# A change to a kernel

A Trainium2 kernel in Tile for eight cores. Each change is traced through the code before it is run; then its result is given, and at the end why.

## The inputs

From the reference program:

~~~python
D_MODEL = 2048
BATCH = 1
SEQ = 256
DEPTH = 2
HEAD_DIM = 128
N_HEADS = D_MODEL // HEAD_DIM
H_DIFF = N_HEADS // 4
H_FOX = (N_HEADS - H_DIFF) // 2
H_DIL = N_HEADS - H_FOX - H_DIFF
DIFF_QK_DIM = HEAD_DIM // 2
DIFF_V_DIM = HEAD_DIM
DIL_PATTERNS = ((128, 1), (512, 4), (2048, 16))
Q_BLOCK = 128
NUM_BUCKETS = 32
MAX_DISTANCE = 2048
D_FF = 4 * D_MODEL
N_MOD = 6
RMS_EPS = 1e-6
FOX_QKV = 3 * H_FOX * HEAD_DIM
DIL_QKV = 3 * H_DIL * HEAD_DIM
DIFF_QK = 4 * H_DIFF * DIFF_QK_DIM
DIFF_V = H_DIFF * DIFF_V_DIM
P_IN = FOX_QKV + H_FOX + DIL_QKV + DIFF_QK + DIFF_V
SPLIT_IDX = [FOX_QKV, FOX_QKV + H_FOX, FOX_QKV + H_FOX + DIL_QKV, FOX_QKV + H_FOX + DIL_QKV + DIFF_QK]
kernel_name = "hybrid_fox_dilated_diff_adaln"
_drawn_inputs = setup_float32
def setup_float32(seed: int = 0) -> dict:
    key = jax.random.key(0)
    ks = jax.random.split(key, 18)
    f32 = jnp.float32
    nrm = lambda k, shape, s: jax.random.normal(k, shape, f32) * s
    return {
        "x": nrm(ks[0], (BATCH, SEQ, D_MODEL), 1.0),
        "c": nrm(ks[1], (BATCH, D_MODEL), 1.0),
        "w_ada": nrm(ks[2], (DEPTH, D_MODEL, N_MOD * D_MODEL), 0.5 * D_MODEL ** -0.5),
        "b_ada": nrm(ks[3], (DEPTH, N_MOD * D_MODEL), 0.02),
        "norm1_g": 1.0 + nrm(ks[4], (DEPTH, D_MODEL), 0.05),
        "w_in": nrm(ks[5], (DEPTH, D_MODEL, P_IN), D_MODEL ** -0.5),
        "b_forget": 2.0 + nrm(ks[6], (DEPTH, H_FOX), 0.5),
        "lambda_q1": nrm(ks[7], (DEPTH, DIFF_QK_DIM), 0.1),
        "lambda_k1": nrm(ks[8], (DEPTH, DIFF_QK_DIM), 0.1),
        "lambda_q2": nrm(ks[9], (DEPTH, DIFF_QK_DIM), 0.1),
        "lambda_k2": nrm(ks[10], (DEPTH, DIFF_QK_DIM), 0.1),
        "diff_subln_g": 1.0 + nrm(ks[11], (DEPTH, DIFF_V_DIM), 0.05),
        "w_out": nrm(ks[12], (DEPTH, D_MODEL, D_MODEL), D_MODEL ** -0.5),
        "norm2_g": 1.0 + nrm(ks[13], (DEPTH, D_MODEL), 0.05),
        "w_mlp1": nrm(ks[14], (DEPTH, D_MODEL, D_FF), D_MODEL ** -0.5),
        "w_mlp2": nrm(ks[15], (DEPTH, D_FF, D_MODEL), D_FF ** -0.5),
        "rel_table": nrm(ks[16], (NUM_BUCKETS, H_DIL + H_DIFF), 0.5),
        "final_norm_g": 1.0 + nrm(ks[17], (D_MODEL,), 0.05),
    }
def setup_float32(seed=0):
    import zlib
    import numpy as np
    out = dict(_drawn_inputs(seed))
    spreads = {}
    factors = {'lambda_q1': 3.587,
     'lambda_k1': 5.643,
     'lambda_q2': 8.0,
     'lambda_k2': 7.144,
     'diff_subln_g': 4.45}
    for name, (base, spread) in spreads.items():
        noise = np.random.default_rng([zlib.crc32(name.encode()), seed]).standard_normal(out[name].shape)
        drawn = base * np.exp(spread * noise) if base else spread * noise
        out[name] = __import__('jax').numpy.asarray(drawn.astype(out[name].dtype))
    for name, factor in factors.items():
        out[name] = (out[name] * factor).astype(out[name].dtype)
    return out
def setup_inputs():
    return {k: jnp.asarray(v).astype(jnp.bfloat16) for k, v in setup_float32(0).items()}
~~~

## The kernel

This version passes the check below. Parts that the changes do not touch are left out, as marked.

~~~python
import math
import numpy as np
import ml_dtypes
import concourse.bass as bass
from concourse import mybir
BF = mybir.dt.bfloat16
F32 = mybir.dt.float32
ALU = mybir.AluOpType
ACT = mybir.ActivationFunctionType
AX = mybir.AxisListType
GROUPS = [list(range(8))]
D = 2048
EPS = 1e-6
NEG = -1.0e30
LAM_INIT = [0.8 - 0.6 * math.exp(-0.3 * l) for l in range(2)]
def input_shard_spec():
    m = ("core_a", "core_b", "hbm")
    return {
        "x": (None, None, m),
        "norm1_g": (None, m),
        "norm2_g": (None, m),
        "final_norm_g": (m,),
        "w_out": (None, None, m),
        "w_mlp1": (None, None, m),
        "w_mlp2": (None, m, None),
    }
def _bucket(dist):
    n = np.maximum(dist, 0)
    nf = np.maximum(n, 1).astype(np.float32)
    large = 16 + (np.log(nf / np.float32(16)) / np.float32(math.log(128.0)) * np.float32(16)).astype(np.int32)
    return np.where(n < 16, n, np.minimum(large, 31))
def _onehot():
    dist = np.arange(384) - 127
    e = np.zeros((35, 384), np.float32)
    ok = dist >= 0
    b = _bucket(dist)
    for j in range(384):
        if ok[j]:
            e[b[j], j] = 1.0
    c = ok * ((dist <= 128).astype(int) + (dist % 4 == 0) + (dist % 16 == 0))
    lc = np.where(c > 0, np.log(np.maximum(c, 1)), NEG)
    hi = lc.astype(ml_dtypes.bfloat16)
    lo = np.where(c > 0, lc - hi.astype(np.float64), 0.0)
    e[32] = hi.astype(np.float32)
    e[33] = lo
    e[34] = np.where(ok, 0.0, NEG)
    return np.ascontiguousarray(e[:, ::-1]).astype(ml_dtypes.bfloat16)
def _core_table():
    t = np.zeros((8, 128, 40), np.float32)
    for r in range(8):
        fox, dil, diff = r < 3, 3 <= r < 6, r >= 6
        if diff:
            t[r, :64, 0] = 64 ** -0.5
            t[r, 64:, 1] = 64 ** -0.5
            t[r, :, 2] = -0.5
            t[r, :, 3] = 1.0
        else:
            t[r, :, 0] = 128 ** -0.5
            t[r, :, 4] = 1.0
        for s in range(2):
            if fox:
                t[r, :, 5 + s * 6 + 2 * r + s] = 1.0
            else:
                t[r, :32, 17 + s * 10 + 2 * r - 6 + s] = 1.0
            if dil:
                t[r, 32:34, 17 + s * 10] = 1.0
            else:
                t[r, 34, 17 + s * 10] = 1.0
    return t
def kernel(tc, ins, outs):
    nc = tc.nc
    V, A, T, S = nc.vector, nc.scalar, nc.tensor, nc.sync
    ident_np = np.eye(128, dtype=np.float32)
    tri_np = np.triu(np.ones((128, 128), np.float32))
    pair = np.concatenate([ident_np, tri_np, ident_np[::-1]], axis=1).astype(ml_dtypes.bfloat16).view(np.float32)
    c_cst = nc.inline_tensor(
        np.concatenate([np.broadcast_to(pair, (8, 128, 192)), _core_table()], axis=2).copy(), name="c_cst"
    )
    c_hot = nc.inline_tensor(_onehot(), name="c_hot")
    loads = []
    depth = [4]
    def load(out, in_):
        d = S.dma_start(out, in_)
        if len(loads) >= depth[0]:
            tc.add_manual_dep(
                d.ins, loads[-depth[0]].ins.name,
                mybir.DependencyInfo(mybir.DependencyClass.Sync, mybir.DependencyReason.DATA),
                reason="bounded queue",
            )
        loads.append(d)
    with tc.sbuf_pool(name="sb", bufs=1) as P, tc.sbuf_pool(name="wk", bufs=2) as WK, tc.psum_pool(
        name="ps", bufs=1
    ) as PS:
        wout = {0: P.tile([128, 16, 256], BF, name="wout0", tag="wout")}
        for q in range(2):
            src = ins["w_out"][0].rearrange("(k p) n -> p k n", p=128)[:, 4 * q:4 * q + 4, :]
            load(wout[0][:, 4 * q:4 * q + 4, :], src)
        pid = S.partition_id()
        apid = A.partition_id()
        cst = P.tile([128, 232], F32, name="cst")
        hot = P.tile([35, 384], BF, name="hot")
        rows = P.tile([14, 256], BF, name="rows")
        rows2 = P.tile([5, 256], BF, name="rows2")
        crow = P.tile([16, 128], BF, name="crow")
        relx = P.tile([35, 10], BF, name="relx")
        bfg = P.tile([128, 12], BF, name="bfg")
        lamr = P.tile([1, 4, 128], BF, name="lamr")
        xin = P.tile([128, 2, 256], BF, name="xin")
        A.preload_act_table_set("natural_log_exp_and_others")
        V.memset(relx[:], 1.0)
        V.memset(rows2[:], 0.0)
        A.dma_start(crow[:], ins["c"][0, :].rearrange("(k p) -> k p", p=128))
        A.dma_start(relx[0:32, :], ins["rel_table"][:, :])
        A.dma_start(hot[:], c_hot[:, :])
        A.dma_start(cst[:], c_cst[bass.ds(apid, 1), :, :].rearrange("o p n -> (o p) n"))
        A.dma_start(rows[0:12, :], ins["b_ada"].rearrange("l (j n) -> (l j) n", n=D)[:, bass.ds(apid * 256, 256)])
        wf = P.tile([128, 2, 2, 6], BF, name="wf")
        for l in range(2):
            A.dma_start(
                wf[:, l], ins["w_in"][l, bass.ds(apid * 256, 256), 2304:2310].rearrange("(j p) n -> p j n", p=128)
            )
        G = nc.gpsimd
        G.dma_start(rows[12:14, :], ins["norm1_g"][:, :])
        G.dma_start(xin[:], ins["x"][0].rearrange("(h p) n -> p h n", p=128))
        G.dma_start(rows2[0:2, :], ins["norm2_g"][:, :])
        G.dma_start(rows2[2:3, :], ins["final_norm_g"].rearrange("(o n) -> o n", o=1))
        G.dma_start(rows2[3:5, 0:128], ins["diff_subln_g"][:, :])
        G.dma_start(bfg[:], ins["b_forget"].rearrange("l h -> (l h)").partition_broadcast(128))
        for i, n in enumerate(("lambda_q1", "lambda_k1", "lambda_q2", "lambda_k2")):
            G.dma_start(lamr[:, i, :], ins[n].rearrange("(o l) d -> o (l d)", o=1))
        cb = cst[:, 0:192].bitcast(BF)
        ident, tri, flip = cb[:, 0:128], cb[:, 128:256], cb[:, 256:384]
        tab = cst[:, 192:232]
        identf = P.tile([128, 128], F32, name="identf")
        trix = P.tile([128, 128], BF, name="trix")
        V.tensor_copy(identf[:], ident)
        V.tensor_scalar(trix[:], tri, 1.0, None, ALU.subtract)
        ones = P.tile([128, 128], F32, name="ones")
        onesb = P.tile([128, 128], BF, name="onesb")
        oned = P.tile([128, 128], BF, name="oned")
        epst = P.tile([128, 1], F32, name="epst")
        onet = P.tile([128, 1], F32, name="onet")
        V.memset(ones[:], 1.0)
        V.memset(onesb[:], 1.0)
        V.memset(oned[:], 1.0 / 128)
        V.memset(epst[:], EPS)
        V.memset(onet[:], 1.0)
        wada = {}
        def load_ada(l, j):
            w = P.tile([128, 16, 256], BF, name=f"wada{l}_{j}", tag="wada", bufs=4)
            src = ins["w_ada"][l].rearrange("(k p) n -> p k n", p=128)
            for q in range(4):
                load(w[:, 4 * q:4 * q + 4, :], src[:, 4 * q:4 * q + 4, bass.ds(pid * 256 + j * D, 256)])
            wada[l, j] = w
        r3 = S.snap((pid * 11) >> 5)
        r6 = S.snap((pid + 2) >> 3)
        why = "follows from the core index being in range(8)"
        def within(v, hi):
            return nc.s_assert_within(v, 0, hi, skip_runtime_bounds_check_because=why)
        r3 = within(r3, 2)
        r6 = within(r6, 1)
        qb = within(S.snap(pid * 256 + r3 * 1542 - r6 * 6), 4870)
        kb = within(S.snap(qb + 768 - r6 * 256), 5382)
        vb = within(S.snap(qb + 1536 - r6 * 512), 5894)
        win = {}
        def forget_columns(l):
            V.tensor_copy(
                win[l][:, :, 768:774].rearrange("p (r j) n -> p r j n", j=2),
                wfg[0][:, :, l * 12:(l + 1) * 12].rearrange("p r (j n) -> p r j n", j=2),
            )
        wfg = []
        def load_win(l, extra=()):
            w = P.tile([128, 16, 774], BF, name=f"win{l}", tag="win")
            src = ins["w_in"][l].rearrange("(k p) n -> p k n", p=128)
            n = 0
            for o, base in ((512, vb), (0, qb), (256, kb)):
                depth[0] = 3 if l == 1 and o != 512 else 4
                for q in range(4):
                    load(w[:, 4 * q:4 * q + 4, o:o + 256], src[:, 4 * q:4 * q + 4, bass.ds(base, 256)])
                    n += 1
                    if n in extra:
                        extra[n]()
            depth[0] = 4
            win[l] = w
        def load_wout(l):
            first = 2 if l == 0 else 0
            if l:
                wout[l] = P.tile([128, 16, 256], BF, name=f"wout{l}", tag="wout")
            src = ins["w_out"][l].rearrange("(k p) n -> p k n", p=128)
            for q in range(first, 4):
                load(wout[l][:, 4 * q:4 * q + 4, :], src[:, 4 * q:4 * q + 4, :])
        w1 = {}
        def load_w1(l):
            src = ins["w_mlp1"][l].rearrange("(k p) n -> p k n", p=128)
            for g in range(4):
                w = P.tile([128, 16, 256], BF, name=f"w1_{l}_{g}", tag=f"w1_{g}")
                depth[0] = 3 if g == 1 else 4
                for q in range(4):
                    load(w[:, 4 * q:4 * q + 4, :], src[:, 4 * q:4 * q + 4, g * 256:(g + 1) * 256])
                w1[l, g] = w
        w2 = {}
        def load_w2(l):
            src = ins["w_mlp2"][l].rearrange("(k p) n -> p k n", p=128)
            for g in range(4):
                w = P.tile([128, 8, 512], BF, name=f"w2_{l}_{g}", tag=f"w2_{g}")
                for q in range(4):
                    load(w[:, 2 * q:2 * q + 2, :], src[:, 2 * q:2 * q + 2, g * 512:(g + 1) * 512])
                w2[l, g] = w
        def mmt(name):
            return PS.tile([128, 512], F32, name=name, tag="mm", bufs=4)
        def att(name, dt=F32):
            return PS.tile([128, 512], dt, name=name, tag="sp", bufs=2)
        def tpt(name, dt=F32):
            return PS.tile([128, 512], dt, name=name, tag="small", bufs=2)
        def small(name, dt=F32):
            return PS.tile([128, 512], dt, name=name, tag="small", bufs=2)
        def exchange(dst, src, stream, **kw):
            with tc.collective(replica_groups=GROUPS, shared_outs=[dst[:]], sems=1, stream=stream) as cc:
                inc = cc.remote_dma_broadcast_einops(dst[:], src[:], remote_sem=cc.sems[0], **kw)
                cc.wait_inc(cc.sems[0], inc, acquire=[dst[:]])
        def gather(dst, src, stream):
            exchange(dst, src, stream, repeat="R p f -> S p R f")
        def alltoall(dst, src, stream):
            exchange(dst, src, stream, rearrange="R p S f -> S p R f")
        mods = {}
        mps, latest = {}, {}
        def mod(l, j, add=True):
            ps = small(f"mod{l}_{j}")
            w = wada[l, j]
            for cc in range(2):
                for k in range(16):
                    T.matmul(
                        ps[:, cc * 32:(cc + 1) * 32], w[:, k, cc * 128:(cc + 1) * 128],
                        cT[:, k:k + 1].to_broadcast([128, 32]), start=(k == 0), stop=(k == 15),
                    )
            mps[l, j] = ps
            if add:
                mod_add(l, j)
        def mod_dve(l, j):
            w = wada[l, j]
            accs = [WK.tile([128, 256], F32, name=f"macc{l}_{j}{i}", tag=f"macc{i}", bufs=1) for i in range(2)]
            for k in range(16):
                acc = accs[k % 2]
                if k < 2:
                    i = V.tensor_scalar(acc[:], w[:, k, :], cTf[:, k:k + 1], None, ALU.mult)
                else:
                    i = V.scalar_tensor_tensor(acc[:], w[:, k, :], cTf[:, k:k + 1], acc[:], ALU.mult, ALU.add)
                tc.add_manual_dep(
                    i.ins, latest["mm"].ins.name,
                    mybir.DependencyInfo(mybir.DependencyClass.Sync, mybir.DependencyReason.DATA),
                    reason="not ahead of the chain's work",
                )
                yield accs
        def mod_sum(l, j, accs):
            acc, parts = accs[0], WK.tile([128, 2, 256], BF, name=f"mparts{l}_{j}", tag="mparts", bufs=1)
            V.tensor_tensor(acc[:], acc[:], accs[1][:], ALU.add)
            V.tensor_copy(parts[:, 0, :], acc[:])
            V.tensor_tensor(parts[:, 1, :], acc[:], parts[:, 0, :], ALU.subtract)
            ps = small(f"mod{l}_{j}")
            for cc in range(2):
                for i in range(2):
                    T.matmul(
                        ps[:, cc * 32:(cc + 1) * 32], parts[:, i, cc * 128:(cc + 1) * 128], onesb[:, 0:32],
                        start=(i == 0), stop=(i == 1),
                    )
            mps[l, j] = ps
            mod_add(l, j)
        def steps(gen, n):
            for _ in range(n):
                x = next(gen)
            return x
        def mod_add(l, j):
            m = P.tile([128, 2], F32, name=f"mods{l}_{j}")
            V.tensor_tensor(
                m[:], mps[l, j][:, 0:64].rearrange("p (c n) -> p c n", c=2)[:, :, 0], vT[:, :, l * 6 + j], ALU.add
            )
            mods[l, j] = m
        def gain(l, j, row, name):
            g = P.tile([128, 2], F32, name=name)
            V.scalar_tensor_tensor(g[:], mods[l, j][:], 1.0, vT[:, :, row], ALU.add, ALU.mult)
            return g
        def c_vector():
            tp = att("tp_c", BF)
            T.transpose(tp[:, 0:16], crow[:], ident[0:16, 0:16])
            V.tensor_copy(cT[:], tp[:, 0:16])
            V.tensor_copy(cTf[:], tp[:, 0:16])
        def small_vectors():
            tp2 = att("tp_r", BF)
            for cc in range(2):
                T.transpose(tp2[:, cc * 32:cc * 32 + 14], rows[:, cc * 128:(cc + 1) * 128], ident[0:14, 0:14])
            V.tensor_copy(vT[:, :, 0:14], tp2[:, 0:64].rearrange("p (c n) -> p c n", c=2)[:, :, 0:14])
        def more_vectors():
            tp2 = att("tp_r2", BF)
            for cc in range(2):
                T.transpose(tp2[:, cc * 32:cc * 32 + 5], rows2[:, cc * 128:(cc + 1) * 128], ident[0:5, 0:5])
            V.tensor_copy(vT[:, :, 14:17], tp2[:, 0:64].rearrange("p (c n) -> p c n", c=2)[:, :, 0:3])
            V.tensor_copy(gsub[:], tp2[:, 3:5])
        cT = P.tile([128, 16], BF, name="cT")
        cTf = P.tile([128, 16], F32, name="cTf")
        gsub = P.tile([128, 2], F32, name="gsub")
        vT = P.tile([128, 2, 17], F32, name="vT")
        xres = []
        def load_x():
            for h in range(2):
                tx = att(f"tx{h}", BF)
                for j in range(2):
                    T.transpose(tx[:, j * 128:(j + 1) * 128], xin[:, h, j * 128:(j + 1) * 128], ident)
                xr = WK.tile([128, 2, 128], F32, name=f"xres{h}", tag=f"xres{h}")
                V.tensor_copy(xr[:], tx[:, 0:256].rearrange("p (j t) -> p j t", j=2))
                xres.append(xr)
        def rel_columns():
            relp = P.tile([35, 2, 10], F32, name="relp")
            V.tensor_tensor(
                relp[:], tab[0:35, 17:37].rearrange("p (s n) -> p s n", s=2),
                relx[:].unsqueeze(1).to_broadcast([35, 2, 10]), ALU.mult,
            )
            relf = P.tile([35, 2], F32, name="relf")
            V.tensor_reduce(relf[:], relp[:], AX.X, ALU.add)
            V.tensor_copy(relb[:], relf[:])
        relb = P.tile([35, 2], BF, name="relb")
        toep = nc.dram_tensor("toeplitz", [2, 2, 384], BF)
        bias = P.tile([128, 2, 2, 256], BF, name="bias")
        bhi, blo = bias[:, :, 0, :], bias[:, :, 1, :]
        btab = P.tile([2, 2, 384], BF, name="btab")
        def bias_table():
            bp = mmt("bp")
            T.matmul(bp[0:2, 0:384], relb[:], hot[:], start=True, stop=True)
            A.copy(btab[:, 0, :], bp[0:2, 0:384])
            return bp
        def bias_low(bp):
            V.tensor_tensor(btab[:, 1, :], bp[0:2, 0:384], btab[:, 0, :], ALU.subtract)
        wr = []
        def bias_out():
            wr.append(S.dma_start(toep[:, :, :], btab[:]))
        def bias_in():
            src = bass.AP(toep, 1, [[1, 128], [768, 2], [384, 2], [1, 256]])
            d = S.dma_start(bias[:], src)
            tc.add_manual_dep(
                d.ins, wr[0].ins.name,
                mybir.DependencyInfo(mybir.DependencyClass.Sync, mybir.DependencyReason.DATA),
                reason="table written",
            )
        nlam, lam1p, gbl = [], [], []
        def lambdas():
            lp = P.tile([1, 2, 128], F32, name="lp")
            V.tensor_tensor(lp[:, 0, :], lamr[:, 0, :], lamr[:, 1, :], ALU.mult)
            V.tensor_tensor(lp[:, 1, :], lamr[:, 2, :], lamr[:, 3, :], ALU.mult)
            ls = P.tile([1, 2, 2], F32, name="ls")
            V.tensor_reduce(ls[:], lp[:].rearrange("p a (l d) -> p a l d", l=2), AX.X, ALU.add)
            le = P.tile([1, 2, 2], F32, name="le")
            A.activation(le[:], ls[:], ACT.Exp)
            lam1 = P.tile([1, 2], F32, name="lam1")
            V.tensor_tensor(lam1[:], le[:, 0, :], le[:, 1, :], ALU.subtract)
            return lam1
        def lambdas2(lam1):
            lps = small("lps")
            T.matmul(lps[:, 0:2], ones[0:1, :], lam1[:], start=True, stop=True)
            for l in range(2):
                n = P.tile([128, 1], F32, name=f"nlam{l}")
                V.scalar_tensor_tensor(n[:], lps[:, l:l + 1], LAM_INIT[l], tab[:, 3:4], ALU.add, ALU.mult)
                V.tensor_scalar(n[:], n[:], -1.0, None, ALU.mult)
                nlam.append(n)
                n1 = P.tile([128, 1], F32, name=f"lam1p{l}")
                V.tensor_scalar(n1[:], n[:], 1.0, None, ALU.add)
                lam1p.append(n1)
                g = P.tile([128, 1], F32, name=f"gbl{l}")
                V.tensor_scalar(g[:], gsub[:, l:l + 1], 1.0 - LAM_INIT[l], tab[:, 3:4], ALU.mult, ALU.mult)
                V.tensor_tensor(g[:], g[:], tab[:, 4:5], ALU.add)
                gbl.append(g)
        def new_msg(nm, h):
            return WK.tile([128, 130], F32, name=f"msg{nm}", tag=f"msg{h}")
        def scale_x(xr, G, msgf):
            msg = msgf[:].bitcast(BF)
            for j in range(2):
                V.tensor_scalar(msg[:, j * 129:j * 129 + 128], xr[:, j, :], G[:, j:j + 1], None, ALU.mult)
            return msgf
        def square_x(xr, nm, h):
            sq = WK.tile([128, 2, 128], BF, name=f"sq{nm}", tag=f"sq{h}")
            A.activation(sq[:], xr[:], ACT.Square)
            return sq
        def sum_sq(sq, out, nm):
            sp = small(f"ssq{nm}")
            for j in range(2):
                T.matmul(sp[:, 0:1], sq[:, j, :], onesb[:, 0:1], start=(j == 0), stop=(j == 1))
            V.tensor_copy(out, sp[:, 0:1])
        def post_x(msgf, sh, nm, h, after=None):
            i = V.tensor_copy(msgf[:].bitcast(BF)[:, 0:258].rearrange("p (j n) -> p j n", j=2)[:, :, 128], sh[:])
            if after is not None:
                tc.add_manual_dep(
                    i.ins, after.ins.name,
                    mybir.DependencyInfo(mybir.DependencyClass.Sync, mybir.DependencyReason.DATA),
                    reason="weights first",
                )
            dst = P.tile([128, 8, 130], F32, name=f"xg{nm}", tag=f"xg{h}")
            gather(dst, msgf, h)
            return dst
        def prepare_x(l, h, which, G):
            nm = f"{l}{which}{h}"
            with tc.high_priority():
                sq = square_x(xres[h], nm, h)
                return scale_x(xres[h], G, new_msg(nm, h)), sq
        def send_x(l, h, which, ready, sh):
            msgf, sq = ready
            nm = f"{l}{which}{h}"
            with tc.high_priority():
                sum_sq(sq, msgf[:, 129:130], nm)
            return post_x(msgf, sh, nm, h)
        def rstd_of(parts, nm, h, n=128):
            with tc.high_priority():
                s8 = WK.tile([n, 1], F32, name=f"s8{nm}", tag=f"s8{h}")
                V.tensor_reduce(s8[:], parts, AX.XY, ALU.add)
                A.activation(s8[:], s8[:], ACT.Ln, bias=epst[0:n, :], scale=1.0 / D)
                r = WK.tile([n, 1], F32, name=f"rstd{nm}", tag=f"rstd{h}")
                A.activation(r[:], s8[:], ACT.Exp, scale=-0.5)
                return r
        def rstd_start(xg, nm, h):
            r = rstd_of(xg[:, :, 129:130], nm, h)
            rhl = WK.tile([128, 2], BF, name=f"rhl{nm}", tag=f"rhl{h}")
            with tc.high_priority():
                V.tensor_copy(rhl[:, 0:1], r[:])
                V.tensor_tensor(rhl[:, 1:2], r[:], rhl[:, 0:1], ALU.subtract)
            return r, rhl
        def rstd_rows(r, nm, h):
            rp = small(f"rp{nm}")
            for i in range(2):
                T.matmul(rp[:, 0:128], r[1][:, i:i + 1].to_broadcast([128, 128]), ident, start=(i == 0), stop=(i == 1))
            rb = WK.tile([128, 128], F32, name=f"rb{nm}", tag=f"rb{h}")
            V.tensor_copy(rb[:], rp[:, 0:128])
            return rb
        def chunk(xg, k, n=129):
            r, j = k // 2, k % 2
            return xg[:].bitcast(BF)[:, r, j * 129:j * 129 + n]
        qs = tab[:, 0:2]
        def proj(l, h, xg, st):
            w = win[l]
            nm = f"p{l}{h}"
            rr_ = rstd_start(xg, nm, h)
            r = rr_[0]
            pv = mmt(f"pv{nm}")
            for k in range(16):
                T.matmul(pv[:, 0:262], chunk(xg, k, 128), w[:, k, 512:774], start=(k == 0), stop=(k == 15))
                if k % 4 == 3:
                    yield 540
            if h == 0:
                pb = mmt(f"pb{nm}")
                for k in range(16):
                    T.matmul(
                        pb[:, 0:6], chunk(xg, k)[:, 128:129].to_broadcast([128, 128]), w[:, k, 768:774],
                        start=(k == 0), stop=(k == 15),
                    )
                yield 400
                for s in range(2):
                    for k in range(16):
                        T.matmul(
                            pb[:, 32 + s * 32:64 + s * 32], w[:, k, 512 + s * 128:512 + (s + 1) * 128],
                            chunk(xg, k)[:, 128:129].to_broadcast([128, 32]), start=(k == 0), stop=(k == 15),
                        )
                yield 800
            pq = mmt(f"pq{nm}")
            for k in range(16):
                for s in range(2):
                    latest["p"] = T.matmul(
                        pq[:, s * 129:(s + 1) * 129], w[:, k, s * 128:(s + 1) * 128], chunk(xg, k),
                        start=(k == 0 and s == 0), stop=(k == 15), skip_group_check=True,
                    )
                if k % 4 == 3:
                    yield 540
                if k != 7:
                    continue
                if h == 0:
                    vbias = WK.tile([128, 6], F32, name=f"vb{l}", tag="vbias", bufs=1)
                    V.tensor_tensor(vbias[:], pb[:, 0:6], bfg[:, l * 6:(l + 1) * 6], ALU.add)
                    vc = WK.tile([128, 2], F32, name=f"vc{l}", tag="vc")
                    V.tensor_scalar(
                        vc[:], pb[:, 32:96].rearrange("p (s n) -> p s n", s=2)[:, :, 0], lam1p[l][:], None, ALU.mult
                    )
                    dvb = WK.tile([128, 2, 128], BF, name=f"dvb{l}", tag="dvb", bufs=1)
                    for s in range(2):
                        V.tensor_scalar(dvb[:, s, :], ident, vc[:, s:s + 1], None, ALU.mult)
                    st["vbias"], st["dvb"] = vbias, dvb
                vbias = st["vbias"]
                z = WK.tile([128, 6], F32, name=f"z{nm}", tag="z")
                V.scalar_tensor_tensor(z[:], pv[:, 256:262], r[:], vbias[:], ALU.mult, ALU.add)
                za = WK.tile([128, 6], F32, name=f"za{nm}", tag="za")
                V.scalar_tensor_tensor(za[:], z[:], -1.0, z[:], ALU.mult, ALU.min)
                A.activation(za[:], za[:], ACT.Exp)
                A.activation(za[:], za[:], ACT.Ln, bias=onet[:])
                v = WK.tile([128, 256], BF, name=f"v{nm}", tag="v", bufs=3)
                V.tensor_scalar(v[:], pv[:, 0:256], r[:], None, ALU.mult)
                V.scalar_tensor_tensor(z[:], z[:], 0.0, za[:], ALU.min, ALU.subtract)
                lsel = WK.tile([128, 2, 6], F32, name=f"ls{nm}", tag="lsel")
                V.tensor_tensor(
                    lsel[:], tab[:, 5:17].rearrange("p (s n) -> p s n", s=2),
                    z[:].unsqueeze(1).to_broadcast([128, 2, 6]), ALU.mult,
                )
                lf = WK.tile([128, 2], F32, name=f"lf{nm}", tag="lf", bufs=3)
                V.tensor_reduce(lf[:], lsel[:], AX.X, ALU.add, negate=True)
                lfb = WK.tile([128, 2, 2], BF, name=f"lfb{nm}", tag="lfb", bufs=3)
                V.tensor_copy(lfb[:, 0, :], lf[:])
                V.tensor_tensor(lfb[:, 1, :], lf[:], lfb[:, 0, :], ALU.subtract)
            rb = rstd_rows(rr_, nm, h)
            rbb = rb[:].unsqueeze(1).to_broadcast([128, 2, 128])
            pq3 = pq[:, 0:258].rearrange("p (s n) -> p s n", s=2)
            tq = WK.tile([128, 2, 128], F32, name=f"tq{nm}", tag="tq", bufs=1)
            V.tensor_tensor(tq[:], pq3[:, :, 0:128], rbb, ALU.mult)
            bq = WK.tile([128, 2, 2], F32, name=f"bq{nm}", tag="bq")
            for m in range(2):
                V.tensor_scalar(bq[:, :, m], pq3[:, :, 128], qs[:, m:m + 1], None, ALU.mult)
            q = WK.tile([128, 2, 2, 128], BF, name=f"q{nm}", tag="q")
            for s in range(2):
                V.tensor_scalar(q[:, s, 0, :], tq[:, s, :], qs[:, 0:1], bq[:, s, 0:1], ALU.mult, ALU.add)
                A.activation(q[:, s, 1, :], tq[:, s, :], ACT.Identity, bias=bq[:, s, 1:2], scale=qs[:, 1:2])
            pk = mmt(f"pk{nm}")
            for k in range(16):
                for s in range(2):
                    T.matmul(
                        pk[:, s * 128:(s + 1) * 128], w[:, k, 256 + s * 128:256 + (s + 1) * 128], chunk(xg, k, 128),
                        start=(k == 0 and s == 0), stop=(k == 15), skip_group_check=True,
                    )
                if k % 4 == 3:
                    yield 540
            kT = WK.tile([128, 2, 128], BF, name=f"k{nm}", tag="kT", bufs=3)
            V.tensor_tensor(kT[:], pk[:, 0:256].rearrange("p (s n) -> p s n", s=2), rbb, ALU.mult)
            st[h] = (q, kT, v, lfb)
        def attention(l, h, st):
            nm = f"a{l}{h}"
            q = st[h][0]
            nk = h + 1
            w = nk * 128
            nmx = WK.tile([128, 2, 2], F32, name=f"nmx{nm}", tag="nmx")
            den = WK.tile([128, 2, 2], F32, name=f"den{nm}", tag="den")
            e = WK.tile([128, 2, 2, w], BF, name=f"e{nm}", tag=f"e{h}", bufs=1)
            dg = WK.tile([128, 2, 2, 128], BF, name=f"dgr{nm}", tag="dgr", bufs=1)
            aT = WK.tile([128, 2, nk, 128], BF, name=f"aT{nm}", tag=f"aT{h}", bufs=1)
# ... lines 535 to 602 left out
            sq = WK.tile([128, 256], BF, name=f"ysq{nm}", tag="ysq", bufs=1)
# ... lines 604 to 608 left out
            with tc.high_priority():
                rn = WK.tile([128, 256], F32, name=f"rn{nm}", tag="rn", bufs=1)
                A.activation(rn[:], np_[:, 0:256], ACT.Ln, bias=epst[:])
                A.activation(rn[:], rn[:], ACT.Exp, scale=tab[:, 2:3])
                y = WK.tile([128, 256], BF, name=f"y{nm}", tag=f"y{h}")
                V.scalar_tensor_tensor(y[:], yp[:, 0:256], gbl[l][:], rn[:], ALU.mult, ALU.mult)
            dst = P.tile([128, 8, 256], BF, name=f"yg{l}{h}", tag=f"yg{h}")
            gather(dst, y, h)
            st["y", h] = dst
        def update_x(ps, g, h, nm):
            with tc.high_priority():
                xn = WK.tile([128, 2, 128], F32, name=f"xres{nm}", tag=f"xres{h}")
                for j in range(2):
                    V.scalar_tensor_tensor(xn[:, j, :], ps[:, j * 128:(j + 1) * 128], g[:, j:j + 1], xres[h][:, j, :], ALU.mult, ALU.add)
            xres[h] = xn
        def out_proj(l, h, yg):
            w = wout[l]
            ps = mmt(f"po{l}{h}")
            for k in range(16):
                for j in range(2):
                    T.matmul(
                        ps[:, j * 128:(j + 1) * 128], w[:, k, j * 128:(j + 1) * 128],
                        yg[:, k // 2, (k % 2) * 128:(k % 2 + 1) * 128],
                        start=(k == 0 and j == 0), stop=(k == 15), skip_group_check=True,
                    )
            update_x(ps, mods[l, 2], h, f"o{l}{h}")
        def mlp1(l, h, g, xg, rd, h1):
            w = w1[l, g]
            nm = f"m{l}{h}{g}"
            if g == 0 and h == 0:
                rd["r"] = rstd_start(xg, f"m{l}{h}", h)
            ps = mmt(f"ps{nm}")
            for k in range(16):
                for t in range(2):
                    T.matmul(
                        ps[:, t * 129:(t + 1) * 129], w[:, k, t * 128:(t + 1) * 128], chunk(xg, k),
                        start=(k == 0 and t == 0), stop=(k == 15), skip_group_check=True,
                    )
                if k % 4 == 3:
# ... lines 648 to 652 left out
            t1 = WK.tile([128, 2, 128], F32, name=f"t1{nm}", tag="t1")
            V.tensor_tensor(t1[:], p3[:, :, 0:128], rb[:].unsqueeze(1).to_broadcast([128, 2, 128]), ALU.mult)
            b1 = WK.tile([128, 2], F32, name=f"b1{nm}", tag="b1")
            V.tensor_copy(b1[:], p3[:, :, 128])
            t2 = WK.tile([128, 2, 128], BF, name=f"t2{nm}", tag="t2")
# ... lines 658 to 660 left out
        def mlp2(l, h, g, h1, part):
            w = w2[l, g]
            for u in range(2):
                ps = mmt(f"p2{l}{h}{g}{u}") if u == 0 or g == 3 else ps
                c = 0 if g == 3 else u * 256
                for t in range(2):
                    for k in range(8):
                        latest["mm"] = T.matmul(
                            ps[:, c + t * 128:c + (t + 1) * 128], w[:, k, (2 * u + t) * 128:(2 * u + t + 1) * 128],
                            h1[:, k, :], start=(k == 0), stop=(k == 7),
# ... lines 671 to 686 left out
        def send_part(l, h, part):
            dst = P.tile([128, 8, 256], BF, name=f"rr{l}{h}", tag=f"yg{h}")
            alltoall(dst, part, h)
            return dst
        def reduce_x(l, h, dst):
            ps = mmt(f"pr{l}{h}")
            for r in range(8):
                T.matmul(ps[:, 0:256], ident, dst[:, r, :], start=(r == 0), stop=(r == 7))
            update_x(ps, mods[l, 5], h, f"r{l}{h}")
        def keep_warm(n):
            ps = mmt("warm")
            for _ in range(n):
                T.matmul(ps[:].rearrange("p (a b) -> p a b", b=16), ident, cT[:].unsqueeze(1).to_broadcast([128, 32, 16]), start=True, stop=True)
        def run(gen):
            for _ in gen:
                pass
        def weave(chain, filler):
            for need in chain:
                got = 0
                while got < need:
                    c = next(filler, None)
                    if c is None:
                        break
                    got += c
        gf = vT[:, :, 16]
        last = {}
        def row_bcast(col, name, dt=F32):
            rp = small(f"{name}p")
            for j in range(2):
                d = WK.tile([128, 128], F32, name=f"{name}d{j}", tag="dg")
                V.tensor_scalar(d[:], identf[:], col[:, j:j + 1], None, ALU.mult)
                T.matmul(rp[:, j * 128:(j + 1) * 128], ones[:], d[:], start=True, stop=True)
            t = P.tile([128, 256], dt, name=name)
            A.copy(t[:], rp[:, 0:256])
            return t
        def last_split(h):
            x = WK.tile([128, 2, 2, 128], BF, name=f"xs{h}", tag=f"sq{h}x", bufs=1)
            V.tensor_copy(x[:, 0], xres[h][:])
            V.tensor_tensor(x[:, 1], xres[h][:], x[:, 0], ALU.subtract)
            last.setdefault("x", []).append(x)
        def last_diag():
            dg2 = P.tile([128, 2, 128], BF, name="dg2")
            for j in range(2):
                V.tensor_scalar(dg2[:, j, :], identf[:], mods[1, 5][:, j:j + 1], None, ALU.mult)
            last["dg2"] = dg2
        def last_start(h, t0, nt):
            ps = []
            for j in range(2):
                ps.append((att if h == 0 or t0 == 0 else small)(f"pl{h}{t0}{j}") if j == 0 or t0 else ps[0])
                for i in range(2):
                    T.matmul(
                        ps[j][0:nt, j * 128:(j + 1) * 128], last["x"][h][:, i, j, t0:t0 + nt], ident,
                        start=((j == 0 or t0 > 0) and i == 0), stop=False, skip_group_check=True,
                    )
            return ps
        def last_send(h, t0, nt, ps, rr, send):
            nm = f"f{h}{t0}"
            msgf = WK.tile([nt, 130], F32, name=f"m{nm}", tag=f"msg{h}")
            ss = WK.tile([nt, 2], F32, name=f"ss{nm}", tag="ssl")
            V.memset(msgf[:, 129:130], 0.0)
            sq = WK.tile([nt, 256], BF, name=f"sq{nm}", tag=f"sq{h}")
# ... lines 748 to 768 left out
        def final_stores(parts):
            sums, outs_ = {}, {}
            def reduce_(i):
                _, nt, dst, _ = parts[i]
                s8 = WK.tile([nt, 1], F32, name=f"fs8{i}", tag=f"fs8{i}", bufs=1)
                V.tensor_reduce(s8[:], dst[:, :, 128:129], AX.XY, ALU.add)
                A.activation(s8[:], s8[:], ACT.Ln, bias=epst[0:nt, :], scale=1.0 / D)
                A.activation(s8[:], s8[:], ACT.Exp, scale=-0.5)
                sums[i] = s8
            def out_tile(i):
                nt = parts[i][1]
                if i < 2:
                    outs_[i] = P.tile([nt, 8, 256], BF, name=f"of{i}", tag=f"yg{i}")
                else:
                    outs_[i] = late(f"of{i}")[0:nt, 0:8, :]
            def store(i, k):
                t0, nt, dst, ways = parts[i]
                c = ways[k]
                src, o = dst.bitcast(BF), outs_[i]
                V.tensor_scalar(o[:, c, :], src[:, c, 0:256], sums[i][:], None, ALU.mult)
                S.dma_start(outs[0][0, t0:t0 + nt, :].rearrange("p (r n) -> p r n", r=8)[:, c, :], o[:, c, :])
# ... lines 790 to 804 left out
        def late(name):
            return P.tile([128, 16, 256], BF, name=name, tag="wada", bufs=4)
# ... lines 807 to 814 left out
                            T.matmul(
                                ps[:, c:c + nt], w[:, k, t * 128:(t + 1) * 128], h1[:, k, t0:t0 + nt],
                                start=(k == 0), stop=(k == 7),
                            )
                    src = ps[:, 0:4 * nt].rearrange("p (r n) -> p r n", r=2)
                    with tc.high_priority():
                        if g % 2 == 0:
                            A.copy(part[:, 2 * g:2 * g + 2, :], src)
                        else:
                            V.tensor_copy(part[:, 2 * g:2 * g + 2, :], src)
                    yield 1056
            yield part
        order = tc.manual_schedule(
            engines={mybir.EngineType.PE, mybir.EngineType.DVE, mybir.EngineType.Activation, mybir.EngineType.SP}
        )
        order.__enter__()
        load_ada(0, 1)
        load_ada(0, 0)
        rel_columns()
        c_vector()
        load_x()
        sqs = [square_x(xres[h], f"0a{h}", h) for h in range(2)]
        msgs = [new_msg(f"0a{h}", h) for h in range(2)]
        mod(0, 1, False)
        bps = bias_table()
        small_vectors()
        mod_add(0, 1)
        G1 = gain(0, 1, 12, "G1_0")
        for h in range(2):
            sum_sq(sqs[h], msgs[h][:, 129:130], f"0a{h}")
        for h in range(2):
            scale_x(xres[h], G1, msgs[h])
        bias_low(bps)
        wfg.append(P.tile([128, 8, 24], BF, name="wfg"))
        gather(wfg[0], wf[:].rearrange("p l j n -> p (l j n)"), 2)
        load_win(0, {4: bias_out, 7: bias_in})
        forget_columns(0)
        load_wout(0)
        load_ada(0, 2)
        load_ada(0, 4)
        depth[0] = 3
        load_ada(0, 3)
        depth[0] = 4
        load_w1(0)
        load_w2(0)
        load_ada(0, 5)
        load_ada(1, 1)
        load_ada(1, 0)
        load_win(1)
        depth[0] = 3
        load_wout(1)
        depth[0] = 4
        load_ada(1, 2)
        load_ada(1, 4)
        depth[0] = 3
        load_ada(1, 3)
        load_w1(1)
        load_w2(1)
        load_ada(1, 5)
        mod(0, 0)
        xg = [post_x(msgs[0], mods[0, 0], "0a0", 0)]
        keep_warm(8)
        lam1 = lambdas()
        order.__exit__(None, None, None)
        order = tc.manual_schedule(engines={mybir.EngineType.PE, mybir.EngineType.SP})
        order.__enter__()
        first = proj(0, 0, xg[0], st := {})
        for _ in range(7):
            next(first)
        more_vectors()
        lambdas2(lam1)
        next(first)
        xg.append(post_x(msgs[1], mods[0, 0], "0a1", 1, latest["p"]))
        for l in range(2):
            run(first)
            second = proj(l, 1, xg[1], st)
            weave(attention(l, 0, st), second)
            run(second)
            G2 = [None]
            xg = [None, None]
            def between():
                mod(l, 2)
                yield 800
                mod(l, 4)
                G2[0] = gain(l, 4, 14 + l, f"G2_{l}")
                out_proj(l, 0, st["y", 0])
                ready = prepare_x(l, 0, "b", G2[0])
                yield 2900
                mod(l, 3)
                yield 800
                xg[0] = send_x(l, 0, "b", ready, mods[l, 3])
                yield 100
                keep_warm(3)
                yield 900
                if l == 1:
                    last["gf"] = row_bcast(gf, "gfrow")
                else:
                    keep_warm(2)
                yield 500
                keep_warm(3)
            fill = between()
            weave(attention(l, 1, st), fill)
            run(fill)
            h1 = [WK.tile([128, 8, 128], BF, name=f"h1{l}{h}", tag=f"h1{h}", bufs=1) for h in range(2)]
            rd = [{}, {}]
            run(mlp1(l, 0, 0, xg[0], rd[0], h1[0]))
            run(mlp1(l, 0, 1, xg[0], rd[0], h1[0]))
            out_proj(l, 1, st["y", 1])
            ready = prepare_x(l, 1, "b", G2[0])
            g2 = mlp1(l, 0, 2, xg[0], rd[0], h1[0])
            next(g2), next(g2)
            xg[1] = send_x(l, 1, "b", ready, mods[l, 3])
            run(g2)
            rd[1]["r"] = rstd_start(xg[1], f"m{l}1", 1)
            run(mlp1(l, 0, 3, xg[0], rd[0], h1[0]))
            ga, gb = (mlp1(l, 1, g, xg[1], rd[1], h1[1]) for g in range(2))
            for _ in range(4):
                next(ga)
            next(gb), next(gb)
            run(ga)
            run(gb)
            for g in range(2, 4):
                run(mlp1(l, 1, g, xg[1], rd[1], h1[1]))
            if l == 1:
                last_split(0)
                last_split(1)
                order.__exit__(None, None, None)
                order = tc.manual_schedule(engines={mybir.EngineType.PE, mybir.EngineType.SP, mybir.EngineType.Pool})
                order.__enter__()
            part = [WK.tile([128, 8, 256], BF, name=f"part{l}{h}", tag=f"part{h}", bufs=1) for h in range(2)]
            if l == 1:
                def view(name, n, dt=BF):
                    flat = late(name)[:].rearrange("p a b -> p (a b)").bitcast(dt)
                    return flat[:, 0:8 * n].rearrange("p (r n) -> p r n", r=8)
                dsts = [
                    P.tile([128, 8, 256], BF, name="rr10", tag="yg0")[:], view("rt0", 128), view("rt64", 128),
                    P.tile([128, 8, 130], F32, name="gf00", tag="xg0")[:],
                    P.tile([128, 8, 130], F32, name="gf10", tag="xg1")[0:64], view("gf164", 130, F32)[0:64],
                ]
                with tc.collective(replica_groups=GROUPS, shared_outs=dsts, sems=6, stream=0) as cc:
                    def send(i, **kw):
                        def f(src):
                            inc = cc.remote_dma_broadcast_einops(dsts[i], src[:], remote_sem=cc.sems[i], **kw)
                            cc.wait_inc(cc.sems[i], inc, acquire=[dsts[i]])
                            return dsts[i]
                        return f
# ... lines 961 to 969 left out
                    for i, t0 in enumerate((0, 64)):
# ... lines 971 to 974 left out
                        for n, x in enumerate(mlp2_part(1, 1, t0, 64, h1[1], pt)):
                            if (i, n) == (1, 2):
                                mod_sum(1, 5, acc)
                                last_diag()
                        rts.append(send(1 + i, **a2a)(x))
                    ps = last_start(0, 0, 128)
                    fg = [last_send(0, 0, 128, ps, rr, send(3, **ag))]
                    ps = last_start(1, 0, 64)
                    fg.append(last_send(1, 0, 64, ps, rts[0], send(4, **ag)))
                    ps = last_start(1, 64, 64)
                    fg.append(last_send(1, 64, 64, ps, rts[1], send(5, **ag)))
                order.__exit__(None, None, None)
                order = tc.manual_schedule(
# ... lines 988 to 1012 left out
            next(part2)
            xg = [send_x(1, 0, "a", ready, mods[1, 0]), None]
            run(part2)
            run(mlp2(l, 1, 3, h1[1], part[1]))
# ... lines 1017 to 1022 left out
            next(first), next(first)
            xg[1] = send_x(1, 1, "a", ready, mods[1, 0])
        order.__exit__(None, None, None)
~~~

## The check

Each version is built for the chip and then run in the instruction-level simulator with its race detector on. The run must end, and the outputs must be finite and agree with the reference within bounds. A version can fail by a data race, a semaphore race, a deadlock, NaN or inf, wrong values, a read of memory that it has not written, or a refusal by the build. The simulator fills memory that was never written with NaN and refuses most reads of bytes that still belong to an earlier tile. Tile gives a tile its slot at its first write; tiles of one tag take their slots in the order in which the code first writes them, while other ready work may be reordered; a deadlock over slots is found when the kernel is built.

## Change 1, to the kernel above

~~~diff
--- before.py
+++ after.py
@@ -77,7 +77,7 @@
         np.concatenate([np.broadcast_to(pair, (8, 128, 192)), _core_table()], axis=2).copy(), name="c_cst"
     )
     c_hot = nc.inline_tensor(_onehot(), name="c_hot")
-    loads = []
+    loads, latest = [], {}
     depth = [4]
     def load(out, in_):
         d = S.dma_start(out, in_)
@@ -178,6 +178,8 @@
                 for q in range(4):
                     load(w[:, 4 * q:4 * q + 4, o:o + 256], src[:, 4 * q:4 * q + 4, bass.ds(base, 256)])
                     n += 1
+                    if l == 0 and n == 10:
+                        latest["k"] = loads[-1]
                     if n in extra:
                         extra[n]()
             depth[0] = 4
@@ -223,7 +225,7 @@
         def alltoall(dst, src, stream):
             exchange(dst, src, stream, rearrange="R p S f -> S p R f")
         mods = {}
-        mps, latest = {}, {}
+        mps = {}
         def mod(l, j, add=True):
             ps = small(f"mod{l}_{j}")
             w = wada[l, j]
@@ -459,7 +461,7 @@
             pq = mmt(f"pq{nm}")
             for k in range(16):
                 for s in range(2):
-                    latest["p"] = T.matmul(
+                    T.matmul(
                         pq[:, s * 129:(s + 1) * 129], w[:, k, s * 128:(s + 1) * 128], chunk(xg, k),
                         start=(k == 0 and s == 0), stop=(k == 15), skip_group_check=True,
                     )
@@ -884,7 +886,7 @@
         more_vectors()
         lambdas2(lam1)
         next(first)
-        xg.append(post_x(msgs[1], mods[0, 0], "0a1", 1, latest["p"]))
+        xg.append(post_x(msgs[1], mods[0, 0], "0a1", 1, latest["k"]))
         for l in range(2):
             run(first)
             second = proj(l, 1, xg[1], st)
~~~

### Trace

1. The diff, hunk by hunk.
   - `loads, latest = [], {}`: the dictionary `latest` is created earlier, beside `loads`.
   - `load_win`: with `l == 0 and n == 10`, `latest["k"] = loads[-1]`, a handle to one DMA on the SP queue.
   - `mps = {}`: the later creation of `latest` goes.
   - `proj`: the matmul into `pq` no longer records `latest["p"]`.
   - `post_x(msgs[1], ..., latest["k"])`: the manual dependency of the shift-column copy moves from a PE matmul to a weight DMA. No tile, bank, tag or shape changes.

2. Names. `mod_dve` reads `latest["mm"]`, which `mlp2` writes as `latest["mm"] = T.matmul(...)`. Both are closures inside `kernel`, and `latest` is only subscripted, so the single dictionary made beside `loads` serves them. Is `latest["p"]` read elsewhere? In the printed lines its only reader was the changed call. The omitted ranges (535 to 602, 671 to 686, 748 to 768, 961 to 974, 988 to 1022 among them) could hold another reader, and cannot be tested. The second layer's sends use `send_x`, which passes no `after`.

3. Which DMA is `latest["k"]`? The loop is `for o, base in ((512, vb), (0, qb), (256, kb))` with four `q` each. The first trip, o = 512, gives n = 1 to 4; o = 0 gives n = 5 to 8; o = 256 gives n = 9 to 12. At n = 10 the load is o = 256, q = 1: K columns 256 to 511, k rows 4 to 7. `loads[-1]` is read before `extra[n]()`; moreover `extra` has keys 4 and 7 only, and `bias_out` and `bias_in` call `S.dma_start` directly without appending. So the handle is that K load. `load_win(0, ...)` runs before the changed call, so the key exists.

4. Is the handle of a legal type? `load` itself passes `loads[-depth[0]].ins.name` to `add_manual_dep`, and `d` is what `S.dma_start` returns. `post_x` uses `after.ins.name`, the same attribute. The dependency class is Sync, thus the DVE copy waits for the DMA's completion. The Trainium skill's DMA page says the full increment of 16 means the data landed; Tile makes the semaphore wait.

5. Can the new wait close a cycle? The chain to K load 10: with depth 4, it waits for load 6 of `win0`, and so back through earlier loads to `wada` (0,1), (0,0) and `wout` q = 0, 1. SP runs in manual order, so everything before it on SP must issue first, namely `bias_out` after n = 4 and `bias_in` after n = 7. `bias_out` needs `btab`, from `bias_table` and `bias_low`. These depend on `relb`, `hot` and PE work from the first section, before any `msgs[1]` post. `bias_in` depends on `wr[0]`. None reads `xg[1]`.

6. Slots for those loads. `win` has tag "win" in P with bufs = 1, first user `win0`, so no release is awaited. `wada` has four slots: (0,1) and (0,0) take two. Loads written after n = 10, such as `wada` (0,2) and w1, come later on SP and do not hold load 10. `forget_columns(0)` writes columns 768:774, disjoint from 256:512, after the gather of `wfg`; that gather on stream 2 needs no h = 1 data.

7. Does DVE order trap anything? At the second `manual_schedule` the engines are PE and SP only, so DVE is free to reorder there. The waiting copy may sit in DVE's queue until load 10 lands. DVE work placed ahead of it, or behind it, includes `more_vectors`, `lambdas2` and proj h = 0 copies. Load 10 needs none of these: its cross-engine ancestor `btab` has its `V.tensor_tensor` in `bias_low` in the first manual section, and the waiting copy itself follows that one through load 10. No cycle results.

8. Was the old dependency carrying correctness? The old target was the last `pq` matmul traced before the call. Counting yields of proj(0,0): pv gives four, pb two (400 and 800), so seven `next` calls reach pq's k = 3 yield and the eighth, k = 7. That matmul reads `xg[0]`, so formerly xg1's gather followed xg0's arrival. Now the broadcast of msgs[1] may go earlier, even before stream 0's data arrives. Destinations differ: `xg0` and `xg1` tags, `msg0` and `msg1`. Each `exchange` has its own `tc.collective`, `sems=1`, streams 0 and 1 separate.

9. Can a remote core write `xg1` early? It is its tag's first tile, so no previous reader exists; `shared_outs=[dst[:]]` declares it to the collective. Collective order follows trace order on each core, the same program everywhere. `msgs[1]` data: ssq column, scaled columns and shift column are tracked writes before the broadcast reads them.

10. Weighing: values do not change, all names resolve, and the wait has a producer independent of its waiter. The riskiest new access is the earlier send into `xg1`, closed by `exchange`'s own semaphore and `acquire=[dst[:]]`. A pass is forecast; the residue is an unseen reader of `latest["p"]` or a build-time ordering against the collective.

Verdict before the run: it passes the check (chance of passing: 88 in 100).

### Result

The version passed the check.

## Why change 1 passed

A near version deadlocked:

~~~text
concourse.bass_interp.DeadlockException: Deadlock detected!
Tile win1_349 (needed by I-1528, InstTensorCopy from kernel.py::167) is waiting for a slot of tag 'win' of pool 'sb' (bufs=1); all of that tag's slots are held by win0_261.
Tile wada1_1_339 (needed by I-340, InstDMACopy from kernel.py::83) is waiting for a slot of tag 'wada' of pool 'sb' (bufs=4); all of that tag's slots are held by wada0_2_279, wada0_3_289, wada0_4_284, wada0_5_334.
If the tiles on a line above must be live at the same time, raise bufs= for their tag or give some of them another tag.
[cut]
~~~

From that version to this one:

~~~diff
--- before.py
+++ after.py
@@ -179,5 +179,5 @@
                     load(w[:, 4 * q:4 * q + 4, o:o + 256], src[:, 4 * q:4 * q + 4, bass.ds(base, 256)])
                     n += 1
-                    if n == 10:
+                    if l == 0 and n == 10:
                         latest["k"] = loads[-1]
                     if n in extra:
~~~

The change could most easily have broken at the new wait's target. Both `load_win(0, ...)` and `load_win(1)` are called before `post_x(msgs[1], ..., latest["k"])`. Without `l == 0`, the second call overwrites the handle, so the post waits for a load of `win1`.

That load needs `win0`'s only slot, which stays held until `second`, `proj(0, 1, ...)`, has read it. `second` needs `xg[1]`, which needs that post. SP, in manual order, is also stuck earlier: `load_ada(1, 1)` needs a `wada` slot, and `mod(0, 2)`, a reader that would free one, stands behind `second` on PE.

The message shows both ends: `win1_349` waits for `win0_261`, and `wada1_1_339` waits for `wada0_2_279` and three others. It does not name the post's copy; that link is read from the code, and the one line that differs between the versions, which only picks that post's target, bears it out. I-1528 is likely the copy in `forget_columns`.

With `l == 0`, the handle stays load 10 of `win0`. That tile takes a fresh slot, and no printed ancestor of the load reads `xg[1]`. The deciding rule comes from the code and the message: a Sync wait must not target a load whose slot is freed only by the waiter's own consumers.

On a chip. No chip run of this version is shown, and a pass in the simulator leaves that open.

The trace in hindsight. The forecast was right. Steps 5 and 6 decided it: load 10 of `win0` needs neither `xg[1]` nor a released slot. They never say that `load_win(1)` also runs before the post, so the guard that keeps the handle was only quoted, in step 1.

Step 5 is false in "and `wout` q = 0, 1": counting loads from 0, load 10 is index 19, and the chain is 19, 15, 11, 7, 3. Index 3 is `wada` (0,1), q = 1, with no wait of its own.

Step 9's "Collective order follows trace order on each core" was a guess. The pass settles step 2's doubt over an unseen reader of `latest["p"]`, which would have raised a missing key at the build.

To carry over. When a manual dependency takes its target from a dictionary filled inside a helper, list every call of that helper before the read, take the last one that writes the key, and check that its tile's slot does not wait on the consumer of the dependent instruction.
